# Two-layer network: sequence mixers and grouped top-2 routing over sixteen experts

A Trainium2 kernel in Tile, and a series of changes to it. Each change is traced through the code, then its result is given.

Each layer ends in `moe`, which routes 256 tokens to 16 experts, mostly on VectorE, builds one-hot matrices `G`, and gathers each group of four experts' rows into `xe` by matmul. Eight pairs of experts then run `up`, SiLU, transposes and `down`, and every pair's result is added into four PSUM `acc` tiles through `sT`, the transposes of `G`. Weight units of 2048 columns are loaded by the SP queue into `u` slots, with units 8 and 10 in `b2` tiles and units 11 and 20 in `s` tiles. Tags `u`, `s`, `b2`, `mm` and `acc` have 20, 3, 9, 4 and 4 slots; a slot passes on when its tile's last access is done. Inside the pair loop `manual_schedule` keeps TensorE in program order, while data dependencies order the other engines.

## The inputs

The reference program's inputs, by name, type and shape:

~~~text
x: float32 [1, 256, 1024]
w_in_0: float32 [1024, 2048]
ssm_lam_re: float32 [32, 64]
ssm_lam_im: float32 [32, 64]
ssm_log_dt: float32 [32]
ssm_b_re: float32 [32, 64, 16]
ssm_b_im: float32 [32, 64, 16]
ssm_c_re: float32 [32, 16, 64]
ssm_c_im: float32 [32, 16, 64]
ssm_d: float32 [512]
w_glu: float32 [512, 512]
w_out_0: float32 [1024, 1024]
ln_mix_g_0: float32 [1024]
ln_mix_b_0: float32 [1024]
ln_ffn_g_0: float32 [1024]
ln_ffn_b_0: float32 [1024]
w1_0: float32 [16, 1024, 512]
w3_0: float32 [16, 1024, 512]
w2_0: float32 [16, 512, 1024]
w_in_1: float32 [1024, 2608]
cmp_pos_k: float32 [32, 64]
cmp_w1_k: float32 [2048, 256]
cmp_w2_k: float32 [256, 64]
cmp_pos_v: float32 [32, 64]
cmp_w1_v: float32 [2048, 256]
cmp_w2_v: float32 [256, 64]
w_out_1: float32 [1024, 1024]
ln_mix_g_1: float32 [1024]
ln_mix_b_1: float32 [1024]
ln_ffn_g_1: float32 [1024]
ln_ffn_b_1: float32 [1024]
w1_1: float32 [16, 1024, 512]
w3_1: float32 [16, 1024, 512]
w2_1: float32 [16, 512, 1024]
w_router: float32 [1024, 16]
b_router: float32 [16]
~~~

## The kernel

This version passes the check below. Parts that the changes do not touch are left out, as marked.

~~~python
import math
import numpy as np
import concourse.bacc as bacc
import concourse.bass as bass
import concourse.tile as tile
from concourse import mybir
from concourse.bass_utils import run_bass_kernel_spmd
F32 = mybir.dt.float32
F32R = mybir.dt.float32r
BF = mybir.dt.bfloat16
I32 = mybir.dt.int32
U32 = mybir.dt.uint32
AF = mybir.ActivationFunctionType
ALU = mybir.AluOpType
AX = mybir.AxisListType
P = 128
D = 1024
KC = D // P
T = 256
NE = 16
DE = 512
SL = 64
LIMIT = SL
ALPHA = (2 * 2) ** 0.25
EPS = 1e-5
BIG = 1e30
MAGIC = 12582912.0
RS = (1.50209848, 1.66719475, 1.24933281)
NOSYNC = mybir.DependencyInfo(mybir.DependencyClass.NoSync, mybir.DependencyReason.DATA)
NU = 20
NS = 3
N2 = 9
WARM = 3
ORD = {mybir.EngineType.PE}
WARM0 = 5
WARM2 = 2
LAG = 2
PSC = (lambda h: False, lambda h: True)
OV = 3
LATE = (8, 10)
LATE_S = 11
FIRST = 2
IN_S = 20
CT = (3, 10)
CAP = (5, 9, 19, 20, 10, 14, 12, 10)
class K:
    def __init__(self, ctx, tc, a):
        self.tc, self.nc, self.a = tc, tc.nc, a
        self.const = ctx.enter_context(tc.tile_pool(name="const", bufs=1))
        self.wk = ctx.enter_context(tc.tile_pool(name="wk", bufs=1))
        self.psp = ctx.enter_context(tc.tile_pool(name="ps", bufs=1, space=bass.MemoryType.PSUM))
        self.drp = ctx.enter_context(tc.tile_pool(name="dr", bufs=1, space=bass.MemoryType.DRAM))
        self.R = self.ident = self.lmv = None
        self.mx = self.const.tile([1, 2], F32, name="mx")
        self.mxi = self.const.tile([1, 1], I32, name="mxi")
        self.n = 0
        self.restart(False)
    def restart(self, full):
# ... lines 59 to 62 left out
        self.cap = 0
        self.rest = self.n0 = None
        self.mark = None
        self.loads = None
        self.behind = self.cut = self.tail = None
        self.staged, self.to_split, self.ahead = [], 0, 2
    def uid(self, s):
        self.n += 1
        return f"{s}_{self.n}"
    def sb(self, shape, dt=F32, tag=None, bufs=1):
        return self.wk.tile(shape, dt, tag=tag, bufs=bufs, name=self.uid(tag))
    def u(self, shape=(P, 2048), dt=F32):
        return self.sb(list(shape), dt, tag="u", bufs=NU)
    def s(self, shape=(P, 2048), dt=F32):
        return self.sb(list(shape), dt, tag="s", bufs=NS)
    def b2(self, shape=(P, 512), dt=F32):
        return self.sb(list(shape), dt, tag="b2", bufs=N2)
    def mm(self, shape=(P, 512), dt=F32):
        return self.psp.tile(list(shape), dt, tag="mm", bufs=4, name=self.uid("mm"))
    def acc(self, shape=(P, 512), dt=F32):
        return self.psp.tile(list(shape), dt, tag="acc", bufs=4, name=self.uid("acc"))
    def table(self, name):
        return self.tc.keep_in_program_order(self.nc.scalar.preload_act_table_set(name))
    def follow(self, ins, first):
        self.tc.add_manual_dep(ins.ins, first.ins.name, NOSYNC, reason="order")
    def plan_weights(self, *names):
        for n in names:
            ap = self.a[n]
            order = range(ap.shape[0])
            if n.startswith("moe"):
                self.late += [len(self.plan) + i for i in LATE]
                self.late_s.append(len(self.plan) + LATE_S)
                self.left = self.late + self.late_s
                self.in_s.append(len(self.plan) + IN_S)
                w1, w3, w2 = (lambda p, x=x: [p * 12 + x * 4 + i for i in range(4)] for x in range(3))
                order = w1(0) + w3(0)
# ... lines 99 to 102 left out
    def issue(self, cap=None):
        self.cap = self.cap if cap is None else cap
        while self.issued < len(self.plan):
            if self.issued - self.used - sum(self.used <= i < self.issued for i in self.left) >= self.cap:
                break
            if self.issued in self.left:
                self.tiles.append(None)
                self.issued += 1
                continue
            t = (self.s if self.issued in self.in_s else self.u)()
            n = 1024 if self.issued in self.last else 2048
            for c in range(0, 2048, n):
                d = self.loads = self.nc.sync.dma_start(t[:, c:c + n], self.plan[self.issued][:, c:c + n])
                if self.mark is not None:
                    self.follow(d, self.mark)
            self.tiles.append(t)
            self.issued += 1
    def issue_late(self):
        i = self.late.pop(0)
        self.tiles[i] = [self.b2() for _ in range(4)]
        for j, t in enumerate(self.tiles[i]):
            self.nc.sync.dma_start(t, self.plan[i][:, j * 512:j * 512 + 512])
    def issue_s(self):
        i = self.late_s.pop(0)
        self.tiles[i] = t = self.s()
        self.nc.sync.dma_start(t, self.plan[i])
    def unit(self):
        t = self.tiles[self.used]
        self.used += 1
        return t
    def half(self):
        if self.rest is None:
            t = self.unit()
            self.rest = t[:, 1024:2048]
            return t[:, 0:1024]
        r, self.rest = self.rest, None
        return r
    def halves(self):
        t = self.tiles[self.used] if self.rest is None else None
        if type(t) is list:
            self.used += 1
            self.rest = t[2:4]
            return t[0:2]
        r = self.half()
        return r if type(r) is list else [r[:, 0:512], r[:, 512:1024]]
    def split(self, x, shape=None):
        n = x.shape[-1]
        s = self.s([P, 2, n], F32R)
        a = self.nc.scalar.activation(s[:, 0], x, AF.Copy)
        if self.behind is not None:
            self.follow(a, self.behind)
        self.mark = self.nc.vector.tensor_tensor(s[:, 1], x, s[:, 0].bitcast(F32), ALU.subtract)
        if self.cut is not None:
            self.follow(self.mark, self.cut)
        return s
    def mm3(self, o, l, r, first, last):
        mm = self.nc.tensor.matmul
        mm(o, l[0], r[0], start=first, stop=False, skip_group_check=True)
        mm(o, l[0], r[1], start=False, stop=False, skip_group_check=True)
        self.tail = mm(o, l[1], r[0], start=False, stop=last, skip_group_check=True)
    def jobs(self, js):
        for mm, after in js:
            self.stage()
            mm(self.staged.pop(0))
            if after is not None:
                after()
    def stage(self, n=0):
        self.to_split += n
        while self.to_split and len(self.staged) < self.ahead:
            self.staged.append(self.split(self.half()))
            self.to_split -= 1
            if self.rest is None:
                self.issue()
    def pack(self, name, dt, parts, t=None):
        if t is None:
            t = self.const.tile([P, sum(math.prod(sh) for sh in parts)], dt, name="c_" + name)
# ... lines 179 to 182 left out
        o, r = 0, []
        for sh in parts:
            m = math.prod(sh)
            v = t[:, o:o + m]
            if len(sh) > 1:
                ax = "abcd"[:len(sh)]
                v = v.rearrange(f"p ({' '.join(ax)}) -> p {' '.join(ax)}", **dict(zip(ax, sh)))
            r.append(v)
            o += m
        return r
# ... lines 193 to 201 left out
    def residual(self, hT, out, half, start, behind=None):
        for t in range(2):
            for j in range(4):
                m = self.nc.tensor.matmul(out[half][t][:, j * P:j * P + P], hT[:, half * 4 + j, t * P:t * P + P], self.aident,
                                          start=start and j == 0, stop=False, skip_group_check=True)
                if behind is not None:
                    self.follow(m, behind)
        return m
    def ln_half(self, out, half, ts=(0, 1)):
        if half == 0:
            self.lst = self.sb([P, 2, 2, 6], tag="ln_st")
        for t in ts:
            self.nc.vector.bn_stats(self.lst[:, t, half], out[half][t])
    def ln_scale(self, t):
# ... lines 216 to 224 left out
        def square():
            for j in range(t.stop - t.start):
                c = slice(j, j + 1)
                v.scalar_tensor_tensor(q[:, c], y[:, c], ve[:, c], y[:, c], ALU.mult, ALU.mult)
        square()
# ... lines 230 to 235 left out
    def ln_part(self, n, out, t, h, on_act):
        mv, _, y, _, nm = self.lmv
        c = slice(h * 512, h * 512 + 512)
        if on_act:
            self.nc.scalar.activation(n[:, t, c], out[h][t], AF.Identity, bias=nm[:, t:t + 1], scale=y[:, t:t + 1])
        else:
            self.behind = self.nc.vector.tensor_scalar(n[:, t, c], out[h][t], mv[:, t, 0:1], y[:, t:t + 1], ALU.subtract, ALU.mult)
    def busy(self, x, n):
        pt = self.mm()
# ... lines 245 to 248 left out
    def ln_close(self, out):
        self.busy(self.c512, WARM)
        n = self.n0
        if n is None:
            n = self.u([P, 2, D])
            self.ln_scale(slice(0, 2))
            for h in range(2):
                for t in range(2):
                    self.ln_part(n, out, t, h, t == 1)
        else:
            self.ln_scale(slice(1, 2))
            for h in range(2):
                self.ln_part(n, out, 1, h, h == 1)
        self.n0 = self.lmv = None
        return n
    def ln_first(self, out):
        self.n0 = n = self.u([P, 2, D])
        self.ln_scale(slice(0, 1))
        for h in range(2):
            self.ln_part(n, out, 0, h, True)
    def ln_transpose(self, li, n, store=None):
        nc = self.nc
        hT = self.u([P, KC, T])
        for k in range(KC):
            pt = self.acc() if k in (4, 5) else self.mm()
            for t in range(2):
                nc.tensor.transpose(pt[:, t * P:(t + 1) * P], n[:, t, k * P:(k + 1) * P], self.ident)
            self.scaled(hT[:, k], pt[:, 0:T], li, k, k % 2)
            if store is not None and k % 2:
                nc.sync.dma_start(store[:, k - 1:k + 1], hT[:, k - 1:k + 1])
        return hT
    def scaled(self, o, x, li, k, on_act):
        g, b = self.ln_cols[:, li, 0, k:k + 1], self.ln_cols[:, li, 1, k:k + 1]
        if on_act:
            self.last_act = self.nc.scalar.activation(o, x, AF.Identity, bias=b, scale=g)
        else:
            self.nc.vector.tensor_scalar(o, x, g, b, ALU.mult, ALU.add)
    def route(self, hT, layer):
        nc = self.nc
        pq = self.acc()
        for k in range(KC):
            j = k % 4
            logits = nc.tensor.matmul(pq[j * 32:j * 32 + 32, 0:T], self.wr[:, k], hT[:, k], start=(k < 4), stop=(k >= 4),
                             skip_group_check=True, tile_position=(0, j * 32))
        room = self.b2()
        lq, pieces = room[:, 0:T], room[:, T:]
        piece = lambda a, n: pieces[:, a:a + 2 * n].rearrange("p (t n) -> p t n", t=2)
        nc.vector.tensor_copy(lq, pq[:, 0:T])
        lg = self.mm()
        for t in range(2):
            nc.tensor.matmul(lg[:, t * NE:(t + 1) * NE], lq[:, t * P:(t + 1) * P], self.fold, start=(t == 0),
                             stop=(t == 1), skip_group_check=True)
        aff = self.sb([P, 2, NE], tag="aff")
        self.aff_act = nc.scalar.activation(aff, lg[:, 0:2 * NE].rearrange("p (t e) -> p t e", t=2), AF.Sigmoid)
        sel, msk = piece(0, NE), piece(32, NE)
        nc.vector.tensor_tensor(sel, aff, self.br[:, None, :].broadcast_to([P, 2, NE]), ALU.add)
        s4 = sel.rearrange("p t (g j) -> p (t g) j", j=4)
        pr = pieces[:, 64:112].rearrange("p (t j) -> p t j", t=8)
        nc.vector.tensor_tensor(pr[:, :, 0:3], s4[:, :, 0:3], s4[:, :, 1:4], ALU.add)
        nc.vector.tensor_tensor(pr[:, :, 3:5], s4[:, :, 0:2], s4[:, :, 2:4], ALU.add)
        nc.vector.tensor_tensor(pr[:, :, 5:6], s4[:, :, 0:1], s4[:, :, 3:4], ALU.add)
        gs, key, pen = (piece(208 + 8 * j, 4) for j in range(3))
        gm, km = (pieces[:, 232 + 2 * j:234 + 2 * j] for j in range(2))
        nc.vector.tensor_reduce(gs.rearrange("p t g -> p (t g)"), pr, AX.X, ALU.max)
        nc.vector.tensor_reduce(gm, pr.rearrange("p (t g) j -> p t (g j)", t=2), AX.X, ALU.max)
        nc.vector.tensor_tensor(key, gs, gm[:, :, None].broadcast_to([P, 2, 4]), ALU.is_equal)
        nc.vector.tensor_tensor(key, key, self.iota[:, None, SL:SL + 4].broadcast_to([P, 2, 4]), ALU.mult)
        nc.vector.tensor_reduce(km, key, AX.X, ALU.max)
        nc.vector.tensor_tensor(pen, key, km[:, :, None].broadcast_to([P, 2, 4]), ALU.not_equal)
        nc.vector.scalar_tensor_tensor(msk.rearrange("p t (g j) -> p (t g) j", j=4),
                                       pen.rearrange("p t g -> p (t g)")[:, :, None].broadcast_to([P, 8, 4]), -BIG, s4,
                                       ALU.mult, ALU.add)
        m8 = self.sb([P, 2, 8], tag="m8")
        i8 = self.sb([P, 2, 8], U32, tag="i8")
        for t in range(2):
            nc.vector.max(out=m8[:, t], in_=msk[:, t])
            nc.vector.max_index(out=i8[:, t], in_max=m8[:, t], in_values=msk[:, t])
        i2 = i8[:, :, 0:2]
        oh = pieces[:, 112:176].rearrange("p (t j n) -> p t j n", t=2, j=2)
        nc.vector.tensor_tensor(oh, self.iota16[:, None, None, :].broadcast_to([P, 2, 2, NE]),
                                i2[:, :, :, None].broadcast_to([P, 2, 2, NE]), ALU.is_equal)
        mb = self.sb([P, 2, NE], BF, tag="mb")
        nc.vector.tensor_tensor(mb, oh[:, :, 0], oh[:, :, 1], ALU.add)
        rk = self.mm()
        nc.tensor.matmul(rk[:, 0:NE], self.tri[:, 0], mb[:, 0], start=True, stop=True, skip_group_check=True)
        nc.tensor.matmul(rk[:, NE:2 * NE], self.tri[:, 0], mb[:, 1], start=False, stop=False, skip_group_check=True)
        nc.tensor.matmul(rk[:, NE:2 * NE], self.tri[:, 1], mb[:, 0], start=False, stop=True, skip_group_check=True)
        for t in range(2):
            nc.tensor.matmul(rk[0:1, 64:64 + NE], self.tri[:, 1, 0:1], mb[:, t], start=False, stop=(t == 1),
                             skip_group_check=True)
        mf = piece(176, NE)
        nc.vector.tensor_scalar(mf, mb, -1000.0, 1000.0, ALU.mult, ALU.add)
        kk = self.sb([P, 2, NE], tag="kk")
        nc.vector.tensor_tensor(kk, rk[:, 0:2 * NE].rearrange("p (t e) -> p t e", t=2), mf, ALU.add)
        self.rk, self.kk, self.mb, self.aff = rk, kk, mb, aff
        return logits
    def gates(self, layer):
        nc = self.nc
        self.routed = nc.vector.tensor_reduce(self.mx[:, layer:layer + 1], self.rk[0:1, 64:64 + NE], AX.X, ALU.max)
        self.follow(self.routed, self.hot)
        if layer == 1:
            nc.vector.tensor_tensor(self.mx[:, 0:1], self.mx[:, 0:1], self.mx[:, 1:2], ALU.max)
            nc.vector.tensor_copy(self.mxi, self.mx[:, 0:1])
        if self.R is None:
            self.R = self.const.tile([P, 2, P + 2 * NE], F32R, name="R")
            for t in range(2):
                nc.scalar.activation(self.R[:, t, 0:P], self.ident, AF.Copy)
        w = self.sb([P, 2, NE], tag="gw")
        self.follow(nc.vector.tensor_tensor(w, self.aff, self.mb, ALU.mult), self.hot)
        s = self.sb([P, 2], tag="gsum")
        nc.vector.tensor_reduce(s, w, AX.X, ALU.add)
        nc.vector.reciprocal(s, s)
        g = self.sb([P, 2, NE], tag="gate")
        nc.vector.tensor_tensor(g, w, s[:, :, None].broadcast_to([P, 2, NE]), ALU.mult)
        if self.full:
            ov = self.sb([P, 2, NE], tag="gov")
            nc.vector.scalar_tensor_tensor(ov, self.kk, float(SL), g, ALU.is_ge, ALU.mult)
            self.gov = ov
        gh, gl = self.R[:, :, P:P + NE], self.R[:, :, P + NE:]
        nc.vector.tensor_copy(gh, g)
        nc.vector.tensor_tensor(gl, g, gh.bitcast(F32), ALU.subtract)
    def one_hot(self, q):
        G = self.b2([P, 2, 4, SL], F32R)
        for t in range(2):
            self.hot = self.nc.vector.tensor_tensor(G[:, t], self.iota[:, None, 0:SL].broadcast_to([P, 4, SL]),
                                         self.kk[:, t, q * 4:q * 4 + 4, None].broadcast_to([P, 4, SL]), ALU.is_equal)
        return G
    def gather(self, li, G, ns, xe, ks):
        nc = self.nc
        m = len(ns)
        for k in ks:
            pg = self.mm()
            for i in range(2 * m):
                t, x = i // m, ns[i % m]
                g = G[:, t].rearrange("p e s -> p (e s)")
                nc.tensor.matmul(pg[:, 0:T], x[:, t, k * P:(k + 1) * P], g.bitcast(F32) if m == 1 else g,
                                 start=(i == 0), stop=(i == 2 * m - 1))
            self.scaled(xe[:, k].rearrange("p e s -> p (e s)"), pg[:, 0:T], li, k, k % 2)
    def moe(self, li, layer, n, hT):
        nc = self.nc
        logits = self.route(hT, layer)
        for _ in LATE:
            self.issue_late()
        ns = (n,)
        out = [[self.acc() for _ in range(2)] for _ in range(2)]
        for half in range(2):
            self.tail = self.residual(hT, out, half, True, logits)
        self.busy(self.c512[:, 0:T], WARM2)
        self.issue(CAP[2] + 1)
        G, xe = self.one_hot(0), self.s([P, KC, 4, SL])
        self.cap = CAP[3]
        def up(h, e, ks):
            for k in ks:
                w = self.halves()
                for c in range(2):
                    self.mark = nc.tensor.matmul(h[c * 64:(c + 1) * 64], xe[:, k, e + c], w[c],
                                                 start=(k == 0), stop=(k == KC - 1))
                if k % 2:
                    self.issue()
            return h
        def gate_t(G, p):
            e = (p % 2) * 2
            pst = self.mm()
            pt = pst[:, 0:2 * (P + 2 * NE)].rearrange("p (t n) -> p t n", t=2)
            for t in range(2):
                nc.tensor.matmul(pt[:, t], G[:, t, e:e + 2].rearrange("p e s -> p (e s)"), self.R[:, t], start=(t == 0),
                                 stop=(t == 1), skip_group_check=True)
            sT = self.b2((P, T), F32R)
            nc.vector.tensor_copy(sT.rearrange("p (t n) -> p t n", t=2), pt[:, :, 0:P])
            gs = self.sb([P, 1], tag="gslot", bufs=2)
            for c in range(2):
                s = slice(c * 64, c * 64 + 64)
                g4 = pt[s, :, P:].rearrange("p t (x e) -> p t x e", x=2)[:, :, :, 2 * p + c]
                nc.vector.tensor_reduce(gs[s], g4, AX.XY, ALU.add)
            return sT, gs
        def down(p, half, hx, sT, gs, amid=None):
            y = self.mm()
            for f in range(4):
                if f == 2 and amid is not None:
                    amid()
                w = self.half()
                for c in range(2):
                    self.mark = nc.tensor.matmul(y[c * 64:(c + 1) * 64], hx[:, f, c * 64:(c + 1) * 64], w[:, c * 512:c * 512 + 512],
                                                 start=(f == 0), stop=(f == 3))
                if f % 2:
                    self.issue()
            yh, yl = self.b2(dt=F32R), self.b2(dt=F32R)
            nc.scalar.activation(yh, y, AF.Copy, scale=gs)
            nc.vector.scalar_tensor_tensor(yl, y, gs, yh.bitcast(F32), ALU.mult, ALU.subtract)
            def add():
                for j, yy in enumerate((yh, yl)):
                    for t in range(2):
                        self.tail = nc.tensor.matmul(out[half][t], sT[:, t * P:(t + 1) * P], yy, start=False,
                                                     stop=(p == 7 and j == 1), skip_group_check=True)
                        self.follow(self.tail, self.mark)
                if p == 7:
                    self.ln_half(out, half)
            return add
        def parts(n):
            nh, nl = self.s([P, 2, D], F32R), self.u([P, 2, D], F32R)
            for t in range(2):
                nc.scalar.activation(nh[:, t], n[:, t], AF.Copy)
                nc.gpsimd.tensor_tensor(nl[:, t], n[:, t], nh[:, t].bitcast(F32), ALU.subtract)
            return nh, nl
        self.gather(li, G, ns, xe, range(FIRST))
        h1 = self.mm()
        for k in range(0, KC, 2):
            h1 = up(h1, 0, range(k, k + 2))
            if FIRST + k < KC:
                self.gather(li, G, ns, xe, range(FIRST + k, min(FIRST + k + 2, KC)))
        self.gates(layer)
        rest = []
        with self.tc.manual_schedule(engines=ORD):
            for p in range(NE // 2):
                e = (p % 2) * 2
                if p == 6 and layer == 0:
                    self.nsa_consts()
                if p > 5:
                    self.cap = CAP[p]
                if e == 0 and p < 6:
                    Gn = self.one_hot(p // 2 + 1)
                sg = self.b2((P, DE))
                nc.scalar.activation(sg, h1, AF.Silu)
                if p == 1:
                    ns = parts(n)
                h3 = up(self.mm(), e, range(2))
                while rest:
                    rest.pop(0)()
                h3 = up(h3, e, range(2, KC))
                sT, gs = gate_t(G, p)
                for f2 in range(2):
                    s = slice(f2 * 256, f2 * 256 + 256)
                    nc.vector.tensor_tensor(sg[:, s], sg[:, s], h3[:, s], ALU.mult)
                if p % 2 and p < 6:
                    self.gather(li, Gn, ns, xe, range(KC))
                    G = Gn
                if p == OV and self.full:
                    self.overflow(li, layer, ns, out)
                if p < 7:
                    h1 = up(self.mm(), (e + 2) % 4, range(4))
                ph = self.mm()
                hx = self.b2((P, 4, P))
                for f in range(4):
                    nc.tensor.transpose(ph[:, f * P:(f + 1) * P], sg[:, f * P:(f + 1) * P], self.ident)
                nc.vector.tensor_copy(hx.rearrange("p f s -> p (f s)"), ph)
                if p < 7:
                    h1 = up(h1, (e + 2) % 4, range(4, KC))
                else:
                    rest.append(down(6, 1, *last))
                add = down(p, 0, hx, sT, gs)
                while rest and p < 7:
                    rest.pop(0)()
                if p == 6:
                    last = hx, sT, gs
                    rest.append(add)
                elif p == 7:
                    rest.append(down(p, 1, hx, sT, gs, add))
                else:
                    rest.append(down(p, 1, hx, sT, gs))
                    add()
        for add in rest:
            add()
        return out
    def overflow(self, li, layer, ns, out):
        nc, tc = self.nc, self.tc
        w = self.a[f"moe_{layer}"].rearrange("(x y) p (k c f) -> x y p k c f", x=8, k=2, c=2)
        gt = self.sb([P, 2, 2], tag="ov_g")
        room = [self.b2() for _ in range(2)]
        for r in room:
            self.follow(nc.gpsimd.memset(r[:, 0:1], 0.0), self.routed)
        hh, pieces = ([r[:, j * P:j * P + P] for j in range(4)] for r in room)
        n, hT = pieces[:2]
        with tc.For_i(0, NE // 2, 1) as pair:
            nc.vector.tensor_copy(gt, self.gov[:, :, bass.ds(pair * 2, 2)])
            for c in range(2):
                for t in range(2):
                    for f in range(4):
                        ps, pt = [self.mm() for _ in range(2)], self.mm()
                        for k in range(KC):
                            s = slice(k * P, k * P + P)
                            nc.vector.tensor_tensor(n, ns[0][:, t, s].bitcast(F32), ns[1][:, t, s].bitcast(F32), ALU.add)
                            nc.tensor.transpose(pt[:, 0:P], n, self.ident)
                            self.scaled(hT, pt[:, 0:P], li, k, False)
                            for which in range(2):
                                src = w[bass.ds(pair, 1), which * 4 + k // 2, :, k % 2, c, f * P:(f + 1) * P]
                                nc.gpsimd.dma_start(pieces[2 + which], src.rearrange("o p f -> (o p) f"))
                                nc.tensor.matmul(ps[which][:, 0:P], pieces[2 + which], hT, start=(k == 0), stop=(k == KC - 1))
                        nc.scalar.activation(hh[f], ps[0][:, 0:P], AF.Silu)
                        nc.vector.tensor_tensor(hh[f], hh[f], ps[1][:, 0:P], ALU.mult)
                    for half in range(2):
                        for q in range(4):
                            pp, s = self.mm(), slice(q * P, q * P + P)
                            for f in range(4):
                                src = w[bass.ds(pair, 1), 8 + half * 2 + f // 2, :, f % 2, c, s]
                                nc.gpsimd.dma_start(pieces[f], src.rearrange("o p f -> (o p) f"))
                                nc.tensor.matmul(pp[:, 0:P], hh[f], pieces[f], start=(f == 0), stop=(f == 3))
                            nc.vector.tensor_scalar(n, pp[:, 0:P], gt[:, t, c:c + 1], None, ALU.mult)
                            nc.tensor.matmul(out[half][t][:, s], self.ident, n, start=False, stop=False, skip_group_check=True)
    def cmul(self, eng, o, x, y, t, sign=1):
        sub, add = (ALU.subtract, ALU.add) if sign == 1 else (ALU.add, ALU.subtract)
        eng.tensor_tensor(t[0], x[0], y[0], ALU.mult)
        eng.tensor_tensor(t[1], x[1], y[1], ALU.mult)
        eng.tensor_tensor(o[0], t[0], t[1], sub)
        eng.tensor_tensor(t[0], x[1], y[0], ALU.mult)
        eng.tensor_tensor(t[1], x[0], y[1], ALU.mult)
        eng.tensor_tensor(o[1], t[0], t[1], add)
    def s5_tables(self, load_x, room):
        nc = self.nc
        v, g = nc.vector, nc.gpsimd
        NP = 16
        us, ua, ub = self.u(), self.u(), self.u()
# ... lines 560 to 565 left out
        nc.sync.dma_start(bc, self.a["s5_bc"])
        lr, li, ldt = par[:, 0], par[:, 1], par[:, 2]
        cols = us[:, 0:960].rearrange("p (n a) -> p n a", a=NP)
        ints = us.bitcast(I32)[:, 1424:1456].rearrange("p (n a) -> p n a", a=NP)
        cnt = [0]
        def new():
            cnt[0] += 1
            return cols[:, cnt[0] - 1]
        def tt(a, b, op, o=None):
            o = new() if o is None else o
            v.tensor_tensor(o, a, b, op)
            return o
# ... lines 578 to 584 left out
        def stt(a, sc, b, op0, op1, o=None):
            o = new() if o is None else o
            v.scalar_tensor_tensor(o, a, sc, b, op0, op1)
            return o
        add, mul, sub = ALU.add, ALU.mult, ALU.subtract
        def rnd(x, f):
            m = ts(x, f, MAGIC, mul, add)
            return ts(m, MAGIC, None, sub, o=m)
        def horner(r, cs):
            p = ts(r, cs[-1], None, mul)
            for c in cs[-2::-1]:
                stt(p, c, r, add, mul, o=p)
            return p
        def exp_parts(x):
# ... lines 599 to 606 left out
            for j, kk in enumerate((k1, k2)):
                ts(kk, 127.0, 8388608.0, add, mul, o=ints[:, j])
                e.append(ints[:, j].bitcast(F32))
            return em, e[0], e[1]
        em, e1, e2 = exp_parts(ldt)
        dt = stt(em, 1.0, e1, add, mul)
        tt(dt, e2, mul, o=dt)
        th = tt(li, dt, mul)
        x = tt(lr, dt, mul)
        em, e1, e2 = exp_parts(x)
        mag = stt(em, 1.0, e1, add, mul)
        tt(mag, e2, mul, o=mag)
        E = tt(e1, e2, mul)
# ... lines 620 to 642 left out
        den = tt(lr, lr, mul)
        tt(li, li, mul, o=t1)
        tt(den, t1, add, o=den)
        v.reciprocal(den, den)
        fre = tt(nr, lr, mul)
        tt(aim, li, mul, o=t1)
        tt(fre, t1, add, o=fre)
        tt(fre, den, mul, o=fre)
        fim = tt(aim, lr, mul)
        tt(nr, li, mul, o=t1)
        tt(fim, t1, sub, o=fim)
        tt(fim, den, mul, o=fim)
# ... lines 655 to 693 left out
    def s5_turns(self):
        nc, s5 = self.nc, self.s5
        v, g = nc.vector, nc.gpsimd
        rot, rb, trb, dec = s5["rot"], s5["rb"], s5["trb"], s5["dec"]
        w = lambda x: x[:, :, None].broadcast_to([P, 16, 32])
        A, B, M = trb[:, 0], trb[:, 1], rb[:, 0]
# ... lines 700 to 702 left out
        v.tensor_scalar(M, M, 0.5 / math.pi, MAGIC, ALU.mult, ALU.add)
        v.tensor_scalar(M, M, MAGIC, None, ALU.subtract)
        for c in (-6.28125, -1.93500518798828125e-3, -3.019915981956752864e-7):
            v.scalar_tensor_tensor(A, M, c, A, ALU.mult, ALU.add)
# ... lines 707 to 710 left out
        self.logs = self.table("natural_log_exp_and_others")
        self.follow(nc.scalar.activation(dec, w(s5["d8"]), AF.Copy), self.logs)
        g.memset(dec[:, :, 0:1], 0.0)
        nc.scalar.activation(B, B, AF.Square)
        v.tensor_scalar(rot[:, 0], B, -2.0, 1.0, ALU.mult, ALU.add)
        x, y, t = (rot[:, 0], rot[:, 1]), (w(s5["are"]), w(s5["aim"])), (trb[:, 0], trb[:, 1])
        for o, (a, b), op in ((rb[:, 0], (0, 1), ALU.subtract), (rb[:, 1], (1, 0), ALU.add)):
            v.tensor_tensor(t[0], x[a], y[0], ALU.mult)
            v.tensor_tensor(t[1], x[b], y[1], ALU.mult)
            v.tensor_tensor(o, t[0], t[1], op)
    def s5_powers(self, pw, x, xr, out, room):
        nc = self.nc
        sh = [P, 8, 8, 16]
        for ri in range(2):
            tmp = room.rearrange("p a n -> p (a n)").rearrange("p (q a d h) -> p q a d h", q=2, a=8, d=8)
            for q in range(2):
                s = slice(q * 8, q * 8 + 8)
                bx = lambda y: y[:, s, ri, None, :].broadcast_to(sh)
                bp = lambda j: pw[:, j, s, :, None].broadcast_to(sh)
# ... lines 730 to 733 left out
    def s5_kernel(self, ca, bd):
        nc, s5 = self.nc, self.s5
        nc.gpsimd.memset(bd, 0.0)
        for g in range(2):
            s = slice(g * 64, g * 64 + 64)
            nc.scalar.activation(bd[s, :, :, g * 16:g * 16 + 16], s5["bb"][s], AF.Copy)
        pk = self.mm()
        for k4 in range(4):
            for ri in range(2):
                for q in range(4):
                    pr = k4 * 4 + q
                    nc.tensor.matmul(pk[q * 32:q * 32 + 32, k4 * P:k4 * P + P], bd[:, pr, ri],
                                     ca[ri][:, pr].rearrange("p d h -> p (d h)"), start=(ri == 0), stop=(ri == 1),
                                     skip_group_check=True, tile_position=(0, q * 32))
        ks = self.b2([P, 4, P])
        nc.scalar.activation(ks.rearrange("p k n -> p (k n)"), pk, AF.Copy)
        nc.gpsimd.tensor_tensor(ks[:, :, 0:16], ks[:, :, 0:16], self.s5dd, ALU.add)
        kds = []
        for kh in range(2):
            kd = self.drp.tile([16, 16, P], F32, name=f"kd{kh}")
            nc.sync.dma_start(kd.rearrange("h (g k) n -> g h (k n)", g=8),
                                ks[:, kh * 2:kh * 2 + 2].rearrange("p k n -> p (k n)"))
            kds.append(kd)
        return kds
    def s5_toeplitz(self, kds, kts):
        for kt, kd in zip(kts, kds):
            for j in range(8):
                n = 16 * (8 - j)
                self.nc.sync.dma_start(kt[j * 16:j * 16 + 16, :, P - n:P], kd[:, :, 0:n])
    def s5_transpose(self, x, o):
        nc = self.nc
        for q in range(4):
            pt = self.mm()
            for j in range(4):
                nc.tensor.transpose(pt[:, j * P:j * P + P], x[:, q * 4 + j].rearrange("p d h -> p (d h)"), self.ident)
            nc.scalar.activation(o[:, q * 4:q * 4 + 4].rearrange("p a n -> p (a n)"), pt, AF.Copy)
    def s5_inputs(self, U, w1t):
        ps = [self.mm() for _ in range(2)]
# ... lines 772 to 778 left out
    def s5_states(self, ps, X, tmp):
# ... lines 780 to 783 left out
        C, S = f(s5["rot"][:, 0]), f(s5["rot"][:, 1])
        rb = s5["rb"]
        t0, t1, x0, x1 = (tmp[:, j] for j in range(4))
        def half(o, x, y, a, b, op, t):
            v.tensor_tensor(t[0], x[0], y[a], ALU.mult)
            v.tensor_tensor(t[1], x[1], y[b], ALU.mult)
            v.tensor_tensor(o, t[0], t[1], op)
        half(x0, ps, (C, S), 0, 1, ALU.add, (t0, t1))
        yield
        half(x1, ps[::-1], (C, S), 0, 1, ALU.subtract, (t0, t1))
        yield
        nc.gpsimd.memset(X[:, :, :, 0:1], 0.0)
        v.tensor_tensor_scan(t0, f(s5["dec"]), x0, 0.0, ALU.mult, ALU.add)
        yield
# ... lines 798 to 800 left out
        r = (rb[:, 0, :, 0:31], rb[:, 1, :, 0:31])
        half(X[:, 0, :, 1:32], y, r, 0, 1, ALU.subtract, t)
        yield
        half(X[:, 1, :, 1:32], y, r, 1, 0, ALU.add, t)
        yield
    def s5_output(self, U, X, kts, ca, zy):
        nc = self.nc
        Y, yT = zy[:, 0:1024], zy[:, 1024:2048].rearrange("p (i n) -> p i n", i=8)
        def part(g):
            py = self.mm()
            s = slice(g * 64, g * 64 + 64)
            for m in range(4):
                for st in range(3):
# ... lines 814 to 822 left out
            ys, t = self.b2(), self.b2()
            nc.scalar.activation(ys, py, AF.Copy)
            v = lambda x: x.rearrange("p (m i h) -> p m i h", m=4, i=8)
            self.gelu_tanh(ys, Y.rearrange("p (i m g h) -> p g m i h", i=8, m=4, g=2)[:, g], t, v)
# ... lines 827 to 830 left out
        for b in range(2):
# ... lines 832 to 838 left out
            else:
                nc.scalar.activation(o, pz, AF.Copy)
        yield yT
    def proj_T(self, w, xT, ps):
        for k in range(KC):
            self.mark = self.nc.tensor.matmul(ps, w[:, k * P:k * P + P], xT[:, k], start=(k == 0), stop=(k == KC - 1))
    def split_x(self, xT, eng):
        xs = [self.u([P, KC, T], F32R) for _ in range(2)]
        for k in range(0, KC, 4):
            s = slice(k, k + 4)
            self.behind = self.nc.scalar.activation(xs[0][:, s], xT[:, s], AF.Copy)
            self.cut = eng.tensor_tensor(xs[1][:, s], xT[:, s], xs[0][:, s].bitcast(F32), ALU.subtract)
        return xs
    def job_T(self, xs, evac):
        def mm(st):
            ps = self.mm()
            for k in range(KC):
                w = [st[:, j, k * P:k * P + P] for j in range(2)]
                self.mm3(ps[:, 0:T], w, [x[:, k] for x in xs], k == 0, k == KC - 1)
            self.ps_ = ps
# ... lines 859 to 863 left out
            def mm(st):
                if i == 0:
                    box.extend((ps or self.mm)() for _ in range(2))
                for t in range(2):
                    for kk in range(2):
                        k = i * 2 + kk
                        self.mm3(box[t], [x[:, k, t * P:t * P + P] for x in xs],
                                 [st[:, j, kk * 512:kk * 512 + 512] for j in range(2)], k == 0, k == KC - 1)
            def after():
                if i == 3:
                    for t in range(2):
                        evac(t, box[t])
            return mm, after
        return [mk(i) for i in range(4)]
    def jobs_out(self, lhs, order, out):
        js = []
        def mm(st, k0, h, t):
            for kk in range(2):
                self.mm3(out[h][t], [x[:, t * P:t * P + P] for x in lhs(k0 + kk)],
                         [st[:, j, kk * 512:kk * 512 + 512] for j in range(2)], False, k0 == KC - 2 and kk == 1)
        def both(k0, h):
            return lambda st: [mm(st, k0, h, t) for t in range(2)], ((lambda: self.ln_half(out, h)) if k0 == KC - 2 else None)
# ... lines 886 to 894 left out
        for k0, h in order:
            if (k0, h) == (KC - 4, 1):
                js += [(held.append, None), (final, None)]
            else:
                js += [both(k0, h), both(k0 + 2, h)]
# ... lines 900 to 908 left out
    def mixer0(self):
# ... lines 910 to 935 left out
        U = uu[:, 1].rearrange("p (g k c) -> p g k c", g=8, k=4)
        V = vx[:, 0].rearrange("p (t n) -> p t n", t=2)
        X = vx[:, 1].rearrange("p (r a c) -> p r a c", r=2, a=16)
        def u_out(j):
            def f(ps):
                nc.scalar.activation(uS[:, :, j], ps[:, 0:T].rearrange("p (c i) -> p i c", i=8), AF.Copy)
                if j == 3:
                    ud = self.drp.tile([8, P, P], F32, name="ud")
# ... lines 944 to 961 left out
        def k_out(j):
            return lambda ps: nc.scalar.activation(kT[:, j], ps[:, 0:T], AF.Copy)
        def q_out(j):
            return lambda ps: nc.scalar.activation(qT[:, j], ps[:, 0:T], AF.Copy, scale=0.125)
# ... lines 966 to 978 left out
        S, W, O = self.stick(qT, kT, V, oa)
# ... lines 980 to 1006 left out
        def lhs(k):
            o = oa if k < 4 else ob
            return o[:, 0, k % 4], o[:, 1, k % 4]
# ... lines 1010 to 1018 left out
            def mm(st):
                for j in range(4):
                    o = pg[j // 2][:, (j % 2) * T:(j % 2) * T + T]
                    for kk in range(2):
                        k = i * 2 + kk
                        w = [st[:, s, kk * 512 + j * P:kk * 512 + j * P + P] for s in range(2)]
                        self.mm3(o, w, (hs[:, 0, k], hs[:, 1, k]), k == 0 and j % 2 == 0, k == 3)
# ... lines 1026 to 1075 left out
    def nsa_consts(self):
        self.aux = self.u()
        self.cos, self.sin, cc, self.pos, self.w2c, self.wgate, self.cmask = self.pack(
            "k_nsa", F32, ((2, 2, 32), (2, 2, 32), (2, 32), (2, 16), (2, 2, 64), (KC, 48), (2, 16)), self.aux[:, 0:1024])
        self.ccos = cc[0:64]
    def rope(self, x, t, scaled):
# ... lines 1082 to 1092 left out
        return a.rearrange("p h a d -> p (h a d)")
    def turn(self, x):
        pt = self.mm()
        for j in range(4):
            self.nc.tensor.transpose(pt[:, j * P:j * P + P], x[:, j * P:j * P + P], self.ident)
        return pt.rearrange("p (j n) -> p j n", j=4)
    def mixer1(self, hT):
# ... lines 1100 to 1103 left out
        LT = [lt[:, kv] for kv in range(2)]
# ... lines 1105 to 1125 left out
        KB = small[:, 96:224].rearrange("p (j x c m) -> p j x c m", j=2, x=2, c=2)
        BB = small[:, 256:512].rearrange("p (j n) -> p j n", j=2)
        def gates():
            pg = self.mm()
            for t in range(2):
                for k in range(KC):
                    nc.tensor.matmul(pg[:, t * 48:t * 48 + 48], hT[:, k, t * P:t * P + P], self.wgate[:, k],
                                     start=(k == 0 and t == 0), stop=(k == KC - 1), skip_group_check=True)
            nc.scalar.activation(gt.rearrange("p t h b -> p (t h b)"), pg[:, 0:96], AF.Sigmoid)
            self.table("exp_and_others")
        kk = self.u([P, 2, 2, 2, T], F32R)
        vh = self.u([P, 2, 1024])
        V = vh[:, 0].rearrange("p (t n) -> p t n", t=2)
# ... lines 1139 to 1141 left out
        def k_out(t, ps):
            turned["k", t] = self.rope(ps, t, 0)
# ... lines 1144 to 1169 left out
        def q_out(j):
            def f(t, ps):
                turned[j, t] = self.rope(ps, t, 1)
            return f
# ... lines 1174 to 1226 left out
        def cmp(j):
# ... lines 1228 to 1238 left out
            S = Sc[:, j]
# ... lines 1240 to 1252 left out
        def cmp_turn(j):
            pt = self.mm()
            for t in range(2):
                nc.tensor.transpose(pt[:, t * P:t * P + P], Sc[:, j, t].rearrange("p h m -> p (h m)"), self.ident)
            v.tensor_copy(PcT[:, j].rearrange("p t n -> p (t n)"), pt[:, 0:T])
# ... lines 1258 to 1260 left out
        def head(i, c):
# ... lines 1262 to 1265 left out
            PT = hd["PT"][:, 0:1536].rearrange("p (c b n) -> p c b n", c=2, b=2)[:, c]
# ... lines 1267 to 1307 left out
        def values(i):
# ... lines 1309 to 1311 left out
            for b in range(2):
                for kb in range(2):
                    for c in range(2):
                        PT = hd[i * 2 + c][1]
# ... lines 1316 to 1342 left out
        def then(i, f):
            g = js[i][1]
            js[i] = (js[i][0], lambda: (g(), f()))
# ... lines 1346 to 1364 left out
def col(v):
    return v.reshape(-1, P).T
def layout(**i):
# ... lines 1368 to 1375 left out
    b["fold"] = np.tile(np.eye(32, NE, dtype=np.float32), (4, 1))
# ... lines 1377 to 1426 left out
    b["ccos"] = np.stack([np.tile(f(ang[ce]), (4, 1)) for f in (np.cos, np.sin)], 1).astype(np.float32)
# ... lines 1428 to 1481 left out
def build(arrays):
    from contextlib import ExitStack
    nc = bacc.Bacc("TRN2", target_bir_lowering=False, num_devices=1, dynamic_dma_scratch_size=8192)
    a = {n: nc.dram_tensor(n, v.shape, mybir.dt.from_np(v.dtype), kind="ExternalInput").ap()
         for n, v in arrays.items()}
    out = nc.dram_tensor("out", (P, KC, T), F32, kind="ExternalOutput").ap()
# ... lines 1488 to 1491 left out
def kernel(**inputs):
    arrays = layout(**{n: np.asarray(v) for n, v in inputs.items()})
    r = run_bass_kernel_spmd(build(arrays), [arrays], core_ids=[0])
    o = np.asarray(r.results[0]["out"])
    return np.ascontiguousarray(o.transpose(2, 1, 0).reshape(1, T, D))
~~~

## The check

Each version is built for the chip and then run in the instruction-level simulator with its race detector on. The run must end, and the outputs must be finite and agree with the reference within bounds. A version can fail by a data race (a PSUM bank conflict among them), a semaphore race, a deadlock, NaN or inf, wrong values, a read of memory that it has not written, or a refusal by the build. The simulator fills memory that was never written with NaN and refuses most reads of bytes that still belong to an earlier tile. Tile gives a tile its slot at its first write; tiles of one tag take their slots in the order in which the code first writes them, while other ready work may be reordered; a deadlock over slots is found when the kernel is built.

## Change 1, to the kernel above

~~~diff
--- before.py
+++ after.py
@@ -389,7 +389,11 @@
         logits = self.route(hT, layer)
         for _ in LATE:
             self.issue_late()
-        ns = (n,)
+        nh, nl = self.s([P, 2, D], F32R), n.bitcast(F32R)
+        for t in range(2):
+            nc.scalar.activation(nh[:, t], n[:, t], AF.Copy)
+        ns = nh, nl
+        nc.gpsimd.memset(nl[:, 0, 0:1].bitcast(F32), 0.0)
         out = [[self.acc() for _ in range(2)] for _ in range(2)]
         for half in range(2):
             self.tail = self.residual(hT, out, half, True, logits)
@@ -444,18 +448,18 @@
                 if p == 7:
                     self.ln_half(out, half)
             return add
-        def parts(n):
-            nh, nl = self.s([P, 2, D], F32R), self.u([P, 2, D], F32R)
-            for t in range(2):
-                nc.scalar.activation(nh[:, t], n[:, t], AF.Copy)
-                nc.gpsimd.tensor_tensor(nl[:, t], n[:, t], nh[:, t].bitcast(F32), ALU.subtract)
-            return nh, nl
-        self.gather(li, G, ns, xe, range(FIRST))
+        def low(ks):
+            c = slice(ks.start * P, ks.stop * P)
+            nc.vector.tensor_tensor(nl[:, :, c], n[:, :, c], nh[:, :, c].bitcast(F32), ALU.subtract)
+        self.gather(li, G, (n,), xe, range(FIRST))
+        low(range(FIRST, FIRST + 2))
+        low(range(FIRST + 2, KC))
         h1 = self.mm()
         for k in range(0, KC, 2):
             h1 = up(h1, 0, range(k, k + 2))
             if FIRST + k < KC:
                 self.gather(li, G, ns, xe, range(FIRST + k, min(FIRST + k + 2, KC)))
+        low(range(FIRST))
         self.gates(layer)
         rest = []
         with self.tc.manual_schedule(engines=ORD):
@@ -469,8 +473,6 @@
                     Gn = self.one_hot(p // 2 + 1)
                 sg = self.b2((P, DE))
                 nc.scalar.activation(sg, h1, AF.Silu)
-                if p == 1:
-                    ns = parts(n)
                 h3 = up(self.mm(), e, range(2))
                 while rest:
                     rest.pop(0)()
~~~

The change splits `n` at the start of `moe`, with `nh` in an `s` tile and `nl` laid over `n` itself, adds a one-column memset of `nl`, and fills `nl` by column ranges through `low`. Two things are to be checked: whether every value of `n` survives until its last reader has taken it, and whether the `s` slots suffice for `nh`, `xe` and the weight units.

`nh` is copied from `n` before the memset, but `nl` is `n.bitcast(F32R)`, so `nc.gpsimd.memset(nl[:, 0, 0:1].bitcast(F32), 0.0)` zeroes feature 0 of the first 128 tokens in `n` itself. The gather with `(n,)` and `low(range(FIRST))` read that column afterwards. The value is lost, but wrong numbers need a run, and the slots fail earlier, in the build.

Tag `s` has `NS = 3` slots. Unit 11 (`LATE_S`) gets a tile only in `issue_s`, which `moe` never calls, so it holds one on entry. Unit 20 (`IN_S`) holds another under the cap of 20, and `nh` the third. `xe` is first written by `scaled` in the first gather and finds 3 of 3 taken.

Unit 11 is read by pair 0's `up(h1, (e + 2) % 4, range(4, KC))` and unit 20 by pair 1's next `up`, both against `xe`; `nh` is read by gathers through pair 5, behind those matmuls. No holder can leave before `xe` exists. `Gn` also waits: `G` and eight late tiles, whose readers need `xe`, fill `b2`.

Verdict: it deadlocks.

Result: the version deadlocked.

~~~text
DeadlockException: Deadlock detected!
Tile b2_197_1449 (needed by I-1450, InstTensorTensor from kernel.py::373) is waiting for a slot of tag 'b2' of pool 'wk' (bufs=9); all of that tag's slots are held by b2_164_1313, b2_165_1314, b2_166_1315, b2_167_1316, b2_168_1321, b2_169_1322, b2_170_1323, b2_171_1324, b2_179_1358.
Tile s_180_1361 (needed by I-1365, InstTensorScalarPtr from kernel.py::285) is waiting for a slot of tag 's' of pool 'wk' (bufs=3); all of that tag's slots are held by s_136_1182, s_144_1217, s_172_1329.
If the tiles on a line above must be live at the same time, raise bufs= for their tag or give some of them another tag.
  line 1496, in kernel: r = run_bass_kernel_spmd(build(arrays), [arrays], core_ids=[0])
  line 1490, in build: with tile.TileContext(nc, schedule_with_timeline_sim=False) as tc:
~~~

## Change 2, to the kernel above

~~~diff
--- before.py
+++ after.py
@@ -389,7 +389,10 @@
         logits = self.route(hT, layer)
         for _ in LATE:
             self.issue_late()
-        ns = (n,)
+        nh, nl = self.u([P, 2, D], F32R), self.u([P, 2, D], F32R)
+        for t in range(2):
+            nc.scalar.activation(nh[:, t], n[:, t], AF.Copy)
+        ns = nh, nl
         out = [[self.acc() for _ in range(2)] for _ in range(2)]
         for half in range(2):
             self.tail = self.residual(hT, out, half, True, logits)
@@ -444,18 +447,18 @@
                 if p == 7:
                     self.ln_half(out, half)
             return add
-        def parts(n):
-            nh, nl = self.s([P, 2, D], F32R), self.u([P, 2, D], F32R)
-            for t in range(2):
-                nc.scalar.activation(nh[:, t], n[:, t], AF.Copy)
-                nc.gpsimd.tensor_tensor(nl[:, t], n[:, t], nh[:, t].bitcast(F32), ALU.subtract)
-            return nh, nl
-        self.gather(li, G, ns, xe, range(FIRST))
+        def low(ks):
+            c = slice(ks.start * P, ks.stop * P)
+            nc.vector.tensor_tensor(nl[:, :, c], n[:, :, c], nh[:, :, c].bitcast(F32), ALU.subtract)
+        self.gather(li, G, (n,), xe, range(FIRST))
+        low(range(FIRST, FIRST + 2))
+        low(range(FIRST + 2, KC))
         h1 = self.mm()
         for k in range(0, KC, 2):
             h1 = up(h1, 0, range(k, k + 2))
             if FIRST + k < KC:
                 self.gather(li, G, ns, xe, range(FIRST + k, min(FIRST + k + 2, KC)))
+        low(range(FIRST))
         self.gates(layer)
         rest = []
         with self.tc.manual_schedule(engines=ORD):
@@ -469,8 +472,6 @@
                     Gn = self.one_hot(p // 2 + 1)
                 sg = self.b2((P, DE))
                 nc.scalar.activation(sg, h1, AF.Silu)
-                if p == 1:
-                    ns = parts(n)
                 h3 = up(self.mm(), e, range(2))
                 while rest:
                     rest.pop(0)()
~~~

The change replaces `parts` with `nh` and `nl` in two `u` tiles, written by early ScalarE copies and by `low` on VectorE, for use from the first pair's later gathers on. Two things are to be checked: whether `nl` can get its `u` slot at its first write, after `self.issue(CAP[2] + 1)`, and whether `low` fills each column range of `nl` before a gather reads it.

With `CAP[2] + 1` = 20, `issue` stops at 20 outstanding units beside the three in `self.left` (8, 10, 11). So units 0 to 22 are loaded, 19 of them in `u` and unit 20 in `s`. `nh` is written ahead of that call, and `n` stays live because `low` reads it. `nl` has no write before `low(range(FIRST, FIRST + 2))`, so it stands last: 19 + 2 = 21 claims on `NU = 20` precede it.

The first gather takes `(n,)`, so `up(h1, 0, range(0, 2))` can consume unit 0. That leaves 18 units, `n` and `nh`: 20 of 20.

The two early `low` calls cover columns 256 to 1023 ahead of the gathers that read them, and `low(range(FIRST))` covers the rest before pair 1. That order closes the circle. `nl` waits for a slot; unit 1 is read by `up` at k = 2, which needs `xe[:, 2]`; the gather makes that from `nl`. `n` waits for `low` itself, and `nh` for gathers through pair 5. `h3` cannot free unit 4 either, since its `mm` tile comes behind those of the stalled gathers. Nothing moves, and the build stops.

Verdict: it deadlocks.

Result: the version deadlocked.

~~~text
DeadlockException: Deadlock detected!
Tile b2_198_1449 (needed by I-1450, InstTensorTensor from kernel.py::373) is waiting for a slot of tag 'b2' of pool 'wk' (bufs=9); all of that tag's slots are held by b2_164_1313, b2_165_1314, b2_166_1315, b2_167_1316, b2_168_1321, b2_169_1322, b2_170_1323, b2_171_1324, b2_180_1358.
Tile u_173_1330 (needed by I-1370, InstTensorTensor from kernel.py::452) is waiting for a slot of tag 'u' of pool 'wk' (bufs=20); all of that tag's slots are held by u_110_997, u_116_1040, u_123_1116, u_127_1151, u_128_1166, u_129_1168, u_130_1170, u_131_1172, u_132_1174, u_133_1176, u_134_1178, u_135_1180, u_137_1184, u_138_1186, u_172_1329, u_179_1356, u_79_728, u_80_730, u_81_732, u_82_734.
[cut]
~~~

## Change 3, to the kernel above

~~~diff
--- before.py
+++ after.py
@@ -389,7 +389,10 @@
         logits = self.route(hT, layer)
         for _ in LATE:
             self.issue_late()
-        ns = (n,)
+        nh, nl = self.s([P, 2, D], F32R), n.bitcast(F32R)
+        for t in range(2):
+            nc.scalar.activation(nh[:, t], n[:, t], AF.Copy)
+        ns = nh, nl
         out = [[self.acc() for _ in range(2)] for _ in range(2)]
         for half in range(2):
             self.tail = self.residual(hT, out, half, True, logits)
@@ -444,18 +447,18 @@
                 if p == 7:
                     self.ln_half(out, half)
             return add
-        def parts(n):
-            nh, nl = self.s([P, 2, D], F32R), self.u([P, 2, D], F32R)
-            for t in range(2):
-                nc.scalar.activation(nh[:, t], n[:, t], AF.Copy)
-                nc.gpsimd.tensor_tensor(nl[:, t], n[:, t], nh[:, t].bitcast(F32), ALU.subtract)
-            return nh, nl
-        self.gather(li, G, ns, xe, range(FIRST))
+        def low(ks):
+            c = slice(ks.start * P, ks.stop * P)
+            nc.vector.tensor_tensor(nl[:, :, c], n[:, :, c], nh[:, :, c].bitcast(F32), ALU.subtract)
+        self.gather(li, G, (n,), xe, range(FIRST))
+        low(range(FIRST, FIRST + 2))
+        low(range(FIRST + 2, KC))
         h1 = self.mm()
         for k in range(0, KC, 2):
             h1 = up(h1, 0, range(k, k + 2))
             if FIRST + k < KC:
                 self.gather(li, G, ns, xe, range(FIRST + k, min(FIRST + k + 2, KC)))
+        low(range(FIRST))
         self.gates(layer)
         rest = []
         with self.tc.manual_schedule(engines=ORD):
@@ -469,8 +472,6 @@
                     Gn = self.one_hot(p // 2 + 1)
                 sg = self.b2((P, DE))
                 nc.scalar.activation(sg, h1, AF.Silu)
-                if p == 1:
-                    ns = parts(n)
                 h3 = up(self.mm(), e, range(2))
                 while rest:
                     rest.pop(0)()
~~~

The change splits `n` early in `moe`, with `nh` in an `s` tile and `nl` as a bitcast of `n` that `low` overwrites by column ranges. Two things are to be checked: whether every reader of the original `n` precedes the `low` that overwrites those columns, and whether `nh`, `xe` and the weight units fit the three `s` slots in their first-write order.

In `moe` the original `n` has three kinds of reader: the ScalarE copies into `nh`, the gather with `(n,)` over k = 0 and 1, and `low`. The copies come first. The first two `low` calls overwrite columns 256 to 1023, which that gather does not touch; `low(range(FIRST))` overwrites columns 0 to 255 after it. Each subtraction reads and writes the same columns, and the tracked dependencies keep this order, so the in-place split loses nothing.

The `s` tag has `NS = 3` slots for four live tiles. Unit 11 (`LATE_S`) is in one on entry, since only `issue_s` gives it a tile and `moe` never calls that. Unit 20 (`IN_S`) is in another, within the 23 units that a cap of 20 reaches, and `nh` has the third. `xe` comes fourth, at the `scaled` of the first gather.

Units 11 and 20 are released by `up` matmuls of pairs 0 and 1, which take `xe` as an operand. `nh` is released by pair 5's gather, behind them on the PE. `xe` waits for any one of the three and each waits for `xe`; `Gn` stalls likewise on `b2`, full of `G` and eight late weight tiles.

Verdict: it deadlocks.

Result: the version deadlocked.

~~~text
DeadlockException: Deadlock detected!
Tile b2_197_1448 (needed by I-1449, InstTensorTensor from kernel.py::373) is waiting for a slot of tag 'b2' of pool 'wk' (bufs=9); all of that tag's slots are held by b2_164_1313, b2_165_1314, b2_166_1315, b2_167_1316, b2_168_1321, b2_169_1322, b2_170_1323, b2_171_1324, b2_179_1357.
Tile s_180_1360 (needed by I-1364, InstTensorScalarPtr from kernel.py::285) is waiting for a slot of tag 's' of pool 'wk' (bufs=3); all of that tag's slots are held by s_136_1182, s_144_1217, s_172_1329.
If the tiles on a line above must be live at the same time, raise bufs= for their tag or give some of them another tag.
  line 1495, in kernel: r = run_bass_kernel_spmd(build(arrays), [arrays], core_ids=[0])
  line 1489, in build: with tile.TileContext(nc, schedule_with_timeline_sim=False) as tc:
~~~

## Change 4, to the kernel above

~~~diff
--- before.py
+++ after.py
@@ -504,8 +504,7 @@
                 elif p == 7:
                     rest.append(down(p, 1, hx, sT, gs, add))
                 else:
-                    rest.append(down(p, 1, hx, sT, gs))
-                    add()
+                    rest += [add, down(p, 1, hx, sT, gs)]
         for add in rest:
             add()
         return out
~~~

For pairs 0 to 5 the change queues the half-0 `add` in `rest` ahead of the half-1 one, so that both run during the next pair. Two things are to be checked: whether the nine `b2` slots hold the longer-lived `yh` and `yl` alongside `sT` and the next pair's tiles, and whether the PE order and `self.mark` edges of the deferred matmuls can be satisfied.

Each `add` reads `sT` and its own `yh` and `yl`; queued, they live until the `while rest:` after `h3 = up(self.mm(), e, range(2))` of the next pair. Up to there `b2` holds `sT`, four result tiles, `G`, `Gn` and the new `sg`, which is 8 of `N2 = 9`; the old `hx` makes 9 until the matmuls of `down(p, 1, ...)` finish. In pair 0 the eight late tiles and `G` fill the tag: unit 8's four slots pass to `Gn`, `sg`, `sT`, `hx`. The old `sg`, freed by the transposes, and unit 10's four make room for the four results and the next `sg`. The next `sT` is written after the drain, so the nine suffice.

At the drain `self.mark` is the `h3` matmul for k = 1, already earlier in the PE's program order. `self.follow(self.tail, self.mark)` therefore points backwards and makes no cycle. Each closure holds its own `half`, `sT`, `yh` and `yl`. The deferred matmuls use `start=False` into `out`, and each `out` tile still gets the same terms in the same order of pairs, only later. Pairs 6 and 7 keep their branches.

Verdict: it passes the check.

Result: the version passed the check.

## Change 5, to the kernel above

~~~diff
--- before.py
+++ after.py
@@ -389,7 +389,11 @@
         logits = self.route(hT, layer)
         for _ in LATE:
             self.issue_late()
-        ns = (n,)
+        nh, nl = self.u([P, 2, D], F32R), self.u([P, 2, D], F32R)
+        for t in range(2):
+            nc.scalar.activation(nh[:, t], n[:, t], AF.Copy)
+        ns = nh, nl
+        nc.gpsimd.memset(nl[:, 0, 0:1].bitcast(F32), 0.0)
         out = [[self.acc() for _ in range(2)] for _ in range(2)]
         for half in range(2):
             self.tail = self.residual(hT, out, half, True, logits)
@@ -469,8 +473,6 @@
                     Gn = self.one_hot(p // 2 + 1)
                 sg = self.b2((P, DE))
                 nc.scalar.activation(sg, h1, AF.Silu)
-                if p == 1:
-                    ns = parts(n)
                 h3 = up(self.mm(), e, range(2))
                 while rest:
                     rest.pop(0)()
~~~

The change creates `nh` and `nl` in `u` tiles before the first gather, copies `n` into `nh`, memsets one column of `nl`, and removes the call to `parts`. Two things are to be checked: whether every element of `nl` that `gather` reads has been written with the remainder, and whether the `u` slots hold both tiles alongside the weight units.

The first call, `self.gather(li, G, ns, xe, range(FIRST))`, now gets `ns = nh, nl`, so `m` is 2. At i = 1 and k = 0 it reads `nl[:, 0, 0:128]`. The only write to `nl` is the memset of `nl[:, 0, 0:1]`: one column of 2048. The subtraction that made the remainder stands in `parts`, and its call is deleted. So 127 of the 128 columns in that first read have no writer.

On entry `n` and `hT` occupy two of the `NU = 20` slots, leaving at most 18 for units. `residual` finishes with `hT`, and the two ScalarE copies are the last readers of `n` in `moe`, so both slots come free for `nh` and `nl`. The memset claims its slot before `self.issue(CAP[2] + 1)` adds a load. The slots therefore suffice and the kernel runs.

The copies and the memset complete, the matmul on `nh` issues, and the matmul on `nl` reads bytes that still belong to the slot's earlier tile. The simulator refuses it; a chip would add those stale numbers into `xe`.

Verdict: it reads memory that it has not written, or goes out of bounds.

Result: the version read memory that it had not written, or went out of bounds.

~~~text
RuntimeError: Attempt to read data for sbuf tensor u_173_1330 (id: 122) accessed memory that's potentially conflicting with
  - u_138_1186 (line 73, 
~~~

## Change 6, to the kernel above

~~~diff
--- before.py
+++ after.py
@@ -389,7 +389,10 @@
         logits = self.route(hT, layer)
         for _ in LATE:
             self.issue_late()
-        ns = (n,)
+        nh, nl = self.s([P, 2, D], F32R), self.u([P, 2, D], F32R)
+        for t in range(2):
+            nc.scalar.activation(nh[:, t], n[:, t], AF.Copy)
+        ns = nh, nl
         out = [[self.acc() for _ in range(2)] for _ in range(2)]
         for half in range(2):
             self.tail = self.residual(hT, out, half, True, logits)
@@ -444,18 +447,18 @@
                 if p == 7:
                     self.ln_half(out, half)
             return add
-        def parts(n):
-            nh, nl = self.s([P, 2, D], F32R), self.u([P, 2, D], F32R)
-            for t in range(2):
-                nc.scalar.activation(nh[:, t], n[:, t], AF.Copy)
-                nc.gpsimd.tensor_tensor(nl[:, t], n[:, t], nh[:, t].bitcast(F32), ALU.subtract)
-            return nh, nl
-        self.gather(li, G, ns, xe, range(FIRST))
+        def low(ks):
+            c = slice(ks.start * P, ks.stop * P)
+            nc.vector.tensor_tensor(nl[:, :, c], n[:, :, c], nh[:, :, c].bitcast(F32), ALU.subtract)
+        self.gather(li, G, (n,), xe, range(FIRST))
+        low(range(FIRST, FIRST + 2))
+        low(range(FIRST + 2, KC))
         h1 = self.mm()
         for k in range(0, KC, 2):
             h1 = up(h1, 0, range(k, k + 2))
             if FIRST + k < KC:
                 self.gather(li, G, ns, xe, range(FIRST + k, min(FIRST + k + 2, KC)))
+        low(range(FIRST))
         self.gates(layer)
         rest = []
         with self.tc.manual_schedule(engines=ORD):
@@ -469,8 +472,6 @@
                     Gn = self.one_hot(p // 2 + 1)
                 sg = self.b2((P, DE))
                 nc.scalar.activation(sg, h1, AF.Silu)
-                if p == 1:
-                    ns = parts(n)
                 h3 = up(self.mm(), e, range(2))
                 while rest:
                     rest.pop(0)()
~~~

The change replaces `parts` with an early split of `n`, with `nh` in an `s` tile and `nl` in a `u` tile that `low` fills by column ranges. Two things are to be checked: whether `nh` and `xe` fit the `s` slots beside the units held there, and whether `nl` obtains a `u` slot at its first write, behind the loads of `self.issue(CAP[2] + 1)`.

Four tiles want the `NS = 3` slots of tag `s`. Unit 11 (`LATE_S`) holds one on entry, because only `issue_s` gives it a tile and `moe` never calls it. Unit 20 (`IN_S`) holds one as a load within the cap of 20. `nh` is written by ScalarE next to the top of `moe`. `xe` is written last, by the VectorE branch of `scaled` at k = 0, and has no slot. Unit 11 is read by pair 0's `up` over `range(4, KC)`, unit 20 by an `up` in pair 1, each against `xe`; `nh` is read by gathers through pair 5, behind those matmuls. All three holders wait on the tile that waits for them.

In tag `u`, `self.issue(CAP[2] + 1)` brings the loads to units 0 to 22, 19 of them in `u`; with `n` that is 20 of `NU = 20`. `nl` comes behind them, at the first `low`. Its slot would be unit 0's, freed by `up(h1, 0, range(0, 2))`, which reads `xe`. So `nl` stalls behind `xe`, as does `Gn` behind the late `b2` tiles, and the build finds no way forward.

Verdict: it deadlocks.

Result: the version deadlocked.

~~~text
DeadlockException: Deadlock detected!
Tile u_173_1330 (needed by I-1370, InstTensorTensor from kernel.py::452) is waiting for a slot of tag 'u' of pool 'wk' (bufs=20); all of that tag's slots are held by u_110_997, u_116_1040, u_123_1116, u_127_1151, u_128_1166, u_129_1168, u_130_1170, u_131_1172, u_132_1174, u_133_1176, u_134_1178, u_135_1180, u_137_1184, u_138_1186, u_179_1356, u_76_660, u_79_728, u_80_730, u_81_732, u_82_734.
Tile b2_198_1449 (needed by I-1450, InstTensorTensor from kernel.py::373) is waiting for a slot of tag 'b2' of pool 'wk' (bufs=9); all of that tag's slots are held by b2_164_1313, b2_165_1314, b2_166_1315, b2_167_1316, b2_168_1321, b2_169_1322, b2_170_1323, b2_171_1324, b2_180_1358.
[cut]
~~~
